# A change to a kernel

A Trainium2 kernel in raw Bass. Each change is traced through the code before it is run; then its result is given, and at the end why.

## The inputs

From the reference program:

~~~python
D_MODEL = 1024
BATCH = 1
SEQ = 2048
DEPTH = 1
CHUNK = 128
A_GROUPS = 8
A_GROUP_DIM = D_MODEL // A_GROUPS
A_WIDTH = A_GROUPS * A_GROUP_DIM
B_HEADS = 8
B_HEAD_DIM = D_MODEL // B_HEADS
B_WIDTH = B_HEADS * B_HEAD_DIM
Q_BLOCK = 128
EPS = 1e-6
IN_WIDTHS = (A_WIDTH, A_WIDTH, A_WIDTH, B_WIDTH, B_WIDTH, B_WIDTH, B_WIDTH, D_MODEL, D_MODEL)
IN_PROJ_WIDTH = sum(IN_WIDTHS)
SPLIT_POINTS = tuple(int(p) for p in np.cumsum(IN_WIDTHS)[:-1])
kernel_name = "hybrid_gmlp_stickbreaking_gated_block"
_drawn_inputs = setup_inputs
def setup_inputs(seed: int = 0) -> dict:
    key = jax.random.key(seed)
    ks = jax.random.split(key, 11)
    f32 = jnp.float32
    x = jax.random.normal(ks[0], (BATCH, SEQ, D_MODEL), f32)
    norm_in = 1.0 + 0.02 * jax.random.normal(ks[1], (DEPTH, D_MODEL), f32)
    w_in = jax.random.normal(ks[2], (DEPTH, D_MODEL, IN_PROJ_WIDTH), f32) * D_MODEL ** -0.5
    norm_v = 1.0 + 0.02 * jax.random.normal(ks[3], (DEPTH, A_WIDTH), f32)
    w_s = jax.random.normal(ks[4], (DEPTH, A_GROUPS, CHUNK, CHUNK), f32) * (0.5 * CHUNK ** -0.5)
    b_s = 1.0 + 0.02 * jax.random.normal(ks[5], (DEPTH, A_GROUPS, CHUNK), f32)
    w_o_gmlp = jax.random.normal(ks[6], (DEPTH, A_WIDTH, D_MODEL), f32) * A_WIDTH ** -0.5
    w_o_sb = jax.random.normal(ks[7], (DEPTH, B_WIDTH, D_MODEL), f32) * B_WIDTH ** -0.5
    w_out = jax.random.normal(ks[8], (DEPTH, D_MODEL, D_MODEL), f32) * D_MODEL ** -0.5
    norm_final = 1.0 + 0.02 * jax.random.normal(ks[9], (D_MODEL,), f32)
    return {"x": x, "norm_in": norm_in, "w_in": w_in, "norm_v": norm_v, "w_s": w_s,
            "b_s": b_s, "w_o_gmlp": w_o_gmlp, "w_o_sb": w_o_sb, "w_out": w_out,
            "norm_final": norm_final}
def setup_inputs(seed=0):
    import zlib
    import numpy as np
    out = dict(_drawn_inputs(seed))
    spreads = {}
    factors = {'norm_in': 5.694, 'norm_v': 8.0, 'b_s': 8.0, 'norm_final': 2.849}
    for name, (base, spread) in spreads.items():
        noise = np.random.default_rng([zlib.crc32(name.encode()), seed]).standard_normal(out[name].shape)
        drawn = base * np.exp(spread * noise) if base else spread * noise
        out[name] = __import__('jax').numpy.asarray(drawn.astype(out[name].dtype))
    for name, factor in factors.items():
        out[name] = (out[name] * factor).astype(out[name].dtype)
    return out
~~~

## The kernel

This version passes the check below. Parts that the changes do not touch are left out, as marked.

~~~python
from contextlib import ExitStack
import concourse.bass as bass
from concourse import mybir
from concourse.alu_op_type import AluOpType as ALU
ACT = mybir.ActivationFunctionType
F32 = mybir.dt.float32
F32R = mybir.dt.float32r
P = 128
D = 1024
S = 2048
KT = D // P
NT = S // P
CW = 512
NC = S // CW
HEADS = 8
GROUPS = 8
# ... lines 17 to 19 left out
WT = 2 * P
BANKS = 8
class Scope:
    def __init__(self, nc, memory, prefix):
        self.nc, self.memory, self.prefix, self.used = nc, memory, prefix, []
    def clear(self):
        self.nc.clear_and_free_semaphores(self.used)
        self.nc.all_engine_barrier()
    def sb(self, name, shape, dt=F32):
        return self.memory.enter_context(self.nc.sbuf_tensor(f"{self.prefix}_{name}", shape, dt))
    def ps(self, name, shape):
        return self.memory.enter_context(self.nc.psum_tensor(f"{self.prefix}_{name}", shape, F32))
    def sem(self, name):
        self.used.append(self.nc.alloc_semaphore(name=f"{self.prefix}_{name}"))
        return self.used[-1]
    def sems(self, name, n):
        return [self.sem(f"{name}{i}") for i in range(n)]
def wait_past(eng, sem, count):
    if not (isinstance(count, int) and count == 0):
        eng.wait_ge(sem, count)
# ... lines 40 to 43 left out
class Projection:
    def __init__(self, sc, act_hi, act_lo, banks):
        self.act_hi, self.act_lo, self.banks = act_hi, act_lo, banks
        self.stage = sc.sb("w_stage", [P, 2, KT, WT])
        self.w_hi = sc.sb("w_hi", [P, 2, KT, WT], F32R)
        self.w_lo = sc.sb("w_lo", [P, 2, KT, WT], F32R)
        self.w_loaded = sc.sems("w_loaded", 2)
        self.hi_split = sc.sems("hi_split", 2)
        self.w_ready = sc.sems("w_ready", 2)
        self.full = [sc.sems(f"full{b}_", BANKS) for b in range(2)]
        self.free = sc.sems("free", BANKS)
# ... lines 55 to 71 left out
    def multiply(self, pe, turn, b):
        pe.wait_ge(self.w_ready[b], turn + 1)
        for m in range(2):
            for c in range(NC):
                i = m * NC + c
                out, cols, ws = self.banks[i][:, :], slice(c * CW, (c + 1) * CW), slice(m * P, (m + 1) * P)
                pe.wait_ge(self.free[i], 2 * turn + b + 1)
                for k in range(KT):
                    hi, lo = self.w_hi[:, b, k, ws], self.w_lo[:, b, k, ws]
                    pe.matmul(out, hi, self.act_hi[:, k, cols], start=(k == 0), stop=False)
                    pe.matmul(out, hi, self.act_lo[:, k, cols], start=False, stop=False)
                    mm = pe.matmul(out, lo, self.act_hi[:, k, cols], start=False, stop=(k == KT - 1))
                mm.then_inc(self.full[b][i], 1)
def make_identity(pool, ident, zeroed, done):
    pool.memset(ident[:, :], 0.0).then_inc(zeroed, 1)
# ... lines 87 to 93 stand in the diff
    single = [(VA, ACT.Gelu_apprx_tanh, s["va_T"]), (Q, ACT.Copy, s["q_T"]), (K, ACT.Copy, s["k_T"]),
              (VB, ACT.Copy, s["vb_T"]), (ZB, ACT.Silu, s["zb_T"]), (GA, ACT.Sigmoid, s["ga_T"]),
              (GB, ACT.Sigmoid, s["gb_T"])]
    UZ = KT // 2
    PER = D // WT // 2
    TURNS = UZ + PER * len(single)
    with ExitStack() as memory:
        sc = Scope(nc, memory, "in")
        h_hi = sc.sb("h_hi", [P, KT, S], F32R)
        h_lo = sc.sb("h_lo", [P, KT, S], F32R)
# ... lines 104 to 110 stand in the diff
        mean_sq = sc.sb("mean_sq", [P, 2])
        inv_rms = sc.sb("inv_rms", [P, 2])
        minus_half = sc.sb("minus_half", [P, 1])
        gain_loaded, zeroed, ident_done, half_set = (
            sc.sem(n) for n in ("gain_loaded", "zeroed", "ident_done", "half_set"))
        x_loaded = sc.sems("x_loaded", 2)
        squared = sc.sems("squared", 2)
        mean_done = sc.sems("mean_done", 2)
        rms_done = sc.sems("rms_done", 2)
        scaled = sc.sems("scaled", 2)
        turned = sc.sems("turned", 2)
        hi_done = sc.sems("hi_done", 2)
        lo_done = sc.sems("lo_done", 2)
# ... lines 124 to 128 left out
        def _(sp):
# ... lines 130 to 141 left out
            with sp.Fori(1, UZ) as t:
                for b in range(2):
                    u_at, z_at = sp.snap(U + (2 * t + b) * P), sp.snap(ZA + (2 * t + b) * P)
                    pj.load(sp, t, b, [(pj.stage[:, b, :, 0:P], w_k[:, :, bass.ds(u_at, P)]),
                                       (pj.stage[:, b, :, P:WT], w_k[:, :, bass.ds(z_at, P)])])
            for n, (at, _, _) in enumerate(single):
                with sp.Fori(0, PER) as t:
# ... lines 149 to 154 stand in the diff
            make_identity(pool, ident, zeroed, ident_done)
            pool.wait_ge(half_set, 1)
            with pool.Fori(0, NT // 2) as t:
                for b in range(2):
                    pool.wait_ge(mean_done[b], t + 1)
                    pool.tensor_tensor(inv_rms[:, b:b + 1], mean_sq[:, b:b + 1], minus_half[:, :],
                                       ALU.pow).then_inc(rms_done[b], 1)
# ... lines 162 to 169 left out
        def _(act):
            def sum_squares(t, b):
                act.wait_ge(x_loaded[b], 16 * t + 16)
                act.activation(o_sb[:, 2 * b:2 * b + 2].rearrange("p a c -> p (a c)"), x_sb[:, b], ACT.Square,
                               accum_out=sq_sum[:, b:b + 1]).then_inc(squared[b], 1)
# ... lines 175 to 186 left out
            last = NT // 2 - 1
# ... lines 188 to 231 left out
        def _(dve):
            def mean(t, b):
                dve.wait_ge(squared[b], t + 1)
                dve.tensor_scalar(mean_sq[:, b:b + 1], sq_sum[:, b:b + 1], 1.0 / D, EPS, ALU.mult, ALU.add)\
                    .then_inc(mean_done[b], 1)
# ... lines 237 to 260 left out
            last = NT // 2 - 1
# ... lines 262 to 270 left out
        def _(pe):
            pe.wait_ge(ident_done, 1)
            with pe.Fori(0, NT // 2) as t:
                for b in range(2):
                    pe.wait_ge(scaled[b], t + 1)
                    pe.wait_ge(lo_done[b], t + 1)
                    for k in range(KT):
                        ins = pe.transpose(banks[2 * b + k // 4][:, (k % 4) * P:(k % 4 + 1) * P],
                                           x_sb[:, b, k * P:(k + 1) * P], ident[:, :])
                    ins.then_inc(turned[b], 1)
            for b in range(2):
                pe.wait_ge(lo_done[b], NT // 2 + 1)
# ... lines 283 to 305 stand in the diff
        w_sb = sc.sb("w_sb", [P, GROUPS, P])
        wT_hi = sc.sb("wT_hi", [P, GROUPS, P], F32R)
        wT_lo = sc.sb("wT_lo", [P, GROUPS, P], F32R)
        bias = sc.sb("bias", [P, GROUPS, P])
        gain = sc.sb("gain", [P, GROUPS])
        va = sc.sb("va", [P, 2, GROUPS, P])
        uz = sc.sb("uz", [P, 2, GROUPS, P])
# ... lines 313 to 315 left out
        squares = sc.sb("squares", [P, D])
        sq_sum, mean_sq, inv_rms = (sc.sb(n, [P, 2]) for n in ("sq_sum", "mean_sq", "inv_rms"))
        minus_half = sc.sb("minus_half", [P, 1])
# ... lines 319 to 325 stand in the diff
        m_ps = sc.ps("m_ps", [P, D])
        p_ps = [sc.ps(f"p_ps{n}", [P, CW]) for n in range(4)]
# ... lines 328 to 334 stand in the diff
                "turned", "squared", "mean_done", "rms_done", "v_hi_done", "v_lo_done", "mixed", "gained",
                "biased", "y_done", "y_hi_done", "y_lo_done"))
        va_loaded, uz_loaded, gate_loaded, stored = (
            sc.sems(n, 2) for n in ("va_loaded", "uz_loaded", "gate_loaded", "stored"))
        full, gated = sc.sem("full"), sc.sem("gated")
        block = memory.enter_context(nc.Block())
        def per_two_chunks(eng, body):
            body(0, False)
# ... lines 343 to 350 stand in the diff
                first = isinstance(tile, int) and tile < 2
                if not first:
                    sp.wait_ge(turned, tile - 1)
                sp.dma_start(va[:, b], va_n[:, :, bass.ds(at, P)]).then_inc(va_loaded[b], 16)
                if not first:
                    sp.wait_ge(y_done, tile - 1)
# ... lines 357 to 373 stand in the diff
                    ats = [snap((2 * t + b + 1) * PW + n * P) for n in range(PT)]
                    wait_past(sp, stored[b], 16 * t)
                    sp.dma_start(gate[:, b], ga_k[:, :, bass.ds(at, PW)]).then_inc(gate_loaded[b], 16)
                    if not (last and b == 1):
# ... lines 378 to 383 stand in the diff
            make_identity(pool, ident, zeroed, ident_done)
            pool.wait_ge(w_loaded, 16)
            pool.affine_select(out=w_sb[:, :, :], in_=w_sb[:, :, :], compare_op=ALU.is_ge, fill=0.0, base=0,
                               pattern=[[0, GROUPS], [-1, P]], channel_multiplier=1).then_inc(masked, 1)
            pool.wait_ge(half_set, 1)
            pool.wait_ge(bias_loaded, 16)
            with pool.Fori(0, NT // 2) as t:
                for b in range(2):
                    pool.wait_ge(mean_done, 2 * t + b + 1)
                    pool.tensor_tensor(inv_rms[:, b:b + 1], mean_sq[:, b:b + 1], minus_half[:, :],
                                       ALU.pow).then_inc(rms_done, 1)
                    pool.wait_ge(gained, 2 * t + b + 1)
                    pool.tensor_tensor(y[:, b], y[:, b], bias[:, :, :], ALU.add).then_inc(biased, 1)
        @block.scalar
        def _(act):
            def sum_squares(tile, b):
                act.wait_ge(turned, tile + 1)
                act.activation(squares[:, :], v_ps[:, :], ACT.Square,
                               accum_out=sq_sum[:, b:b + 1]).then_inc(squared, 1)
            def round_v(tile, b):
                act.wait_ge(rms_done, tile + 1)
                if not isinstance(tile, int) or tile >= 2:
                    act.wait_ge(mixed, tile - 1)
                act.activation(v_hi[:, b], v_ps[:, :], ACT.Copy, scale=inv_rms[:, b:b + 1])\
                    .then_inc(v_hi_done, 1)
            def round_y(tile, b, chunk, cb):
                act.wait_ge(y_done, tile + 1)
                if not isinstance(chunk, int) or chunk >= 2:
                    act.wait_ge(full, KT * chunk - KT)
# ... lines 413 to 423 stand in the diff
                    if not (last and b == 1):
                        nxt = PT * (chunk + 1)
                        sum_squares(nxt, 0)
# ... lines 427 to 438 left out
        def _(dve):
            def mean(tile, b):
                dve.wait_ge(squared, tile + 1)
                dve.tensor_scalar(mean_sq[:, b:b + 1], sq_sum[:, b:b + 1], 1.0 / D, EPS, ALU.mult,
                                  ALU.add).then_inc(mean_done, 1)
            def rest_v(tile, b):
                dve.wait_ge(v_hi_done, tile + 1)
                dve.scalar_tensor_tensor(v_lo[:, b], v_ps[:, :], inv_rms[:, b:b + 1],
                                         v_hi[:, b].bitcast(F32), ALU.mult, ALU.subtract).then_inc(v_lo_done, 1)
            def gain_mix(tile, b):
                dve.wait_ge(mixed, tile + 1)
                dve.tensor_tensor(y[:, b], m_ps[:, :].rearrange("p (g t) -> p g t", g=GROUPS),
                                  gain[:, :].unsqueeze(2).to_broadcast([P, GROUPS, P]), ALU.mult)\
                    .then_inc(gained, 1)
            def times_uz(tile, b, loads):
                dve.wait_ge(biased, tile + 1)
                dve.wait_ge(uz_loaded[b], 16 * loads)
                dve.tensor_tensor(y[:, b], y[:, b], uz[:, b], ALU.mult).then_inc(y_done, 1)
            def rest_y(tile, b, cb):
                dve.wait_ge(y_hi_done, tile + 1)
                dve.tensor_tensor(ya_lo[:, cb, :, b * P:(b + 1) * P], y[:, b],
                                  ya_hi[:, cb, :, b * P:(b + 1) * P].bitcast(F32), ALU.subtract)\
                    .then_inc(y_lo_done, 1)
            dve.wait_ge(w_hi_done, 1)
            dve.tensor_tensor(wT_lo[:, :, :].rearrange("p g t -> p (g t)"), m_ps[:, :],
# ... lines 464 to 476 stand in the diff
                    def apply_gate(k):
                        if k == 0:
# ... lines 479 to 507 left out
        def _(pe):
            def turn(tile, b, loads):
                pe.wait_ge(va_loaded[b], 16 * loads)
                wait_past(pe, v_lo_done, tile)
                for g in range(GROUPS):
                    ins = pe.transpose(v_ps[:, g * P:(g + 1) * P], va[:, b, g, :], ident[:, :])
                ins.then_inc(turned, 1)
            def mix(tile, b):
                pe.wait_ge(v_lo_done, tile + 1)
                wait_past(pe, gained, tile)
                for g in range(GROUPS):
# ... lines 519 to 521 left out
                    mm = pe.matmul(m_ps[:, gs], v_lo[:, b, gs], wT_hi[:, g], start=False, stop=True)
                mm.then_inc(mixed, 1)
            pe.wait_ge(ident_done, 1)
            pe.wait_ge(masked, 1)
            for g in range(GROUPS):
                ins = pe.transpose(m_ps[:, g * P:(g + 1) * P], w_sb[:, g, :], ident[:, :])
# ... lines 528 to 535 stand in the diff
                    chunk = 2 * t + b
                    def project(k):
                        if k == 0:
                            pe.wait_ge(y_lo_done, PT * chunk + PT)
                        if isinstance(chunk, int) and chunk == 0 and k % 2 == 0:
                            pe.wait_ge(wo_lo_done, k // 2 + 1)
# ... lines 542 to 544 left out
                        for j in range(KT):
                            pe.matmul(out, wo_hi[:, j, ks], ya_hi[:, b, j], start=(j == 0), stop=False)
                            pe.matmul(out, wo_hi[:, j, ks], ya_lo[:, b, j], start=False, stop=False)
                            mm = pe.matmul(out, wo_lo[:, j, ks], ya_hi[:, b, j], start=False, stop=(j == KT - 1))
# ... lines 549 to 558 left out
QT = CW // P
NSUP = NT // QT
ZW = CW
Z_BANKS = 3
# ... lines 563 to 568 left out
SPLITS = [("q", 0), ("q", 1), ("q", 2), ("k", 0), ("k", 1), ("q", 3), ("k", 2), ("k", 3)]
# ... lines 570 to 582 left out
    order = [0]
# ... lines 584 to 591 left out
def head_order(last):
# ... lines 593 to 605 left out
    order, pending = [], []
# ... lines 607 to 621 left out
    def product():
        _, sup, kt = waiting.pop(0)
# ... lines 624 to 635 left out
def places(order):
    seen = dict.fromkeys("ZWTP", 0)
    for e in order:
        kind = {"V": "T", "B": "T"}.get(e[0], e[0])
# ... lines 640 to 646 stand in the diff
    FIRST = sum(len(z_pieces(n)) for n in range(NSUP - 1))
    W_BUFS = 4
    RESTS = 4
    assert PRODUCTS % W_BUFS == 0
    with ExitStack() as memory:
        sc = Scope(nc, memory, "att")
        ident = sc.sb("ident", [P, P])
# ... lines 654 to 660 stand in the diff
        rest = [sc.sb(f"rest{n}", [P, S + 1]) for n in range(RESTS)]
        wT_hi = [sc.sb(f"wT_hi{n}", [P, CW], F32R) for n in range(W_BUFS)]
        wT_lo = [sc.sb(f"wT_lo{n}", [P, CW], F32R) for n in range(W_BUFS)]
        zb = [sc.sb(f"zb{n}", [P, CW]) for n in range(2)]
        y = [sc.sb(f"y{n}", [P, CW]) for n in range(2)]
        z_ps = [sc.ps(f"z_ps{n}", [P, ZW]) for n in range(Z_BANKS)]
        t_ps = [sc.ps(f"t_ps{n}", [P, CW]) for n in range(T_BANKS)]
# ... lines 668 to 674 stand in the diff
        scanned = sc.sem("scanned")
        weighted = sc.sem("weighted")
        turned = sc.sem("turned")
        hi_copied, lo_copied = sc.sem("hi_copied"), sc.sem("lo_copied")
        product = sc.sem("product")
        zb_loaded, y_done, stored = (sc.sems(n, 2) for n in ("zb_loaded", "y_done", "stored"))
# ... lines 681 to 696 left out
        V_READ = max(n + 1 for n, e in enumerate(kinds) if e[0] == "V")
# ... lines 698 to 716 left out
        def _(sp):
            def load_qk(h):
                row = h * P if isinstance(h, int) else sp.snap(h * P)
                if not isinstance(h, int) or h > 0:
                    sp.wait_ge(qk_done, len(SPLITS) * h)
                sp.dma_start(q_in[:, :], s["q_T"][bass.ds(row, P), :]).then_inc(qk_loaded, 16)
                sp.dma_start(k_in[:, :], s["k_T"][bass.ds(row, P), :]).then_inc(qk_loaded, 16)
            def body(h, last):
# ... lines 725 to 730 left out
                for sup in range(NSUP):
                    n = sup % 2
                    cols = slice(sup * CW, (sup + 1) * CW)
                    wait_past(sp, y_done[n], 2 * h + sup // 2)
                    sp.dma_start(zb[n][:, :], s["zb_T"][bass.ds(row, P), cols]).then_inc(zb_loaded[n], 16)
                    if sup >= 1:
                        m = (sup - 1) % 2
                        sp.wait_ge(y_done[m], 2 * h + ((sup - 1) // 2 + 1))
                        sp.dma_start(s["yb_T"][bass.ds(row, P), (sup - 1) * CW:sup * CW], y[m][:, :])\
                            .then_inc(stored[m], 16)
# ... lines 741 to 752 stand in the diff
                sp.wait_ge(stored[n], 16 * 2 * HEADS)
        @block.gpsimd
        def _(pool):
# ... lines 756 to 775 left out
        def _(act):
# ... lines 777 to 882 left out
        def _(pe):
            def logits(i, at, width, h, n):
# ... lines 885 to 892 left out
                mm = pe.matmul(out, q_lo[:, qs], k_hi[:, ks], start=False, stop=not diagonal)
                if diagonal:
                    mm = pe.matmul(z_ps[n % Z_BANKS][:, width - P:width], ident_r[:, :], mask_r[:, :],
                                   start=False, stop=True)
                mm.then_inc(z_full, 1)
            def body(h, last):
                for e, n in places(head_order(last)):
# ... lines 900 to 903 left out
                    elif e[0] == "Z":
                        sup = e[1] // QT
# ... lines 906 to 924 left out
                    elif e[0] == "P":
                        _, sup, kt = e
# ... lines 927 to 931 left out
                        ks, hi, lo = slice(kt * P, (kt + 1) * P), wT_hi[n % W_BUFS], wT_lo[n % W_BUFS]
                        pe.matmul(bank[:, c0:], v_hi[:, ks], hi[:, c0:], start=(kt == 0), stop=False)
                        pe.matmul(bank[:, c0:], v_hi[:, ks], lo[:, c0:], start=False, stop=False)
                        pe.matmul(bank[:, c0:], v_lo[:, ks], hi[:, c0:], start=False,
                                  stop=(('B', sup, kt) == b_steps(sup)[-1])).then_inc(product, 1)
            pe.wait_ge(consts, 2)
            for n, e in enumerate(early):
                if e == z_pieces(e[1] // QT)[0]:
# ... lines 940 to 950 stand in the diff
        wo_hi, wo_lo, wf_hi, wf_lo = (sc.sb(n, [P, KT, D], F32R) for n in ("wo_hi", "wo_lo", "wf_hi", "wf_lo"))
        y_in = sc.sb("y_in", [P, KT, PW])
# ... lines 953 to 970 stand in the diff
        full, gated, merged, m_hi_done, m_lo_done = (
            sc.sem(n) for n in ("full", "gated", "merged", "m_hi_done", "m_lo_done"))
        x_loaded, full_out, summed, squared, mean_done, rms_done, o_done, stored = (
# ... lines 974 to 985 stand in the diff
                return v if isinstance(v, int) else sp.snap(v)
            def load_x(c, n, tile):
# ... lines 988 to 1013 stand in the diff
        def _(pool):
            pool.memset(minus_half[:, :], -0.5).then_inc(half_set, 1)
            pool.wait_ge(half_set, 1)
            with pool.Fori(0, NPW) as c:
                for n in range(PT):
                    pool.wait_ge(mean_done[n], c + 1)
                    pool.tensor_tensor(inv_rms[:, n:n + 1], mean_sq[:, n:n + 1], minus_half[:, :],
                                       ALU.pow).then_inc(rms_done[n], 1)
        @block.scalar
        def _(act):
            def round_y(c):
                act.wait_ge(y_loaded, 16 * c + 16)
                wait_past(act, full, KT * c)
                act.activation(y_hi[:, :, :], y_in[:, :, :], ACT.Copy).then_inc(y_hi_done, 1)
            def body(c, last):
                for k in range(KT):
                    act.wait_ge(merged, KT * c + (k + 1))
                    if k == 0:
# ... lines 1032 to 1037 stand in the diff
                    act.wait_ge(summed[n], c + 1)
                    wait_past(act, stored[n], 16 * c)
                    act.activation(o_sb[:, n], x_sb[:, n], ACT.Square, accum_out=sq_sum[:, n:n + 1])\
                        .then_inc(squared[n], 1)
                for n in range(PT):
                    act.wait_ge(o_done[n], c + 1)
# ... lines 1044 to 1050 stand in the diff
            body(NPW - 1, True)
            for n in range(PT):
                act.wait_ge(stored[n], 16 * NPW)
        @block.vector
        def _(dve):
            def rest_y(c):
                dve.wait_ge(y_hi_done, c + 1)
                dve.tensor_tensor(y_lo[:, :, :], y_in[:, :, :], y_hi[:, :, :].bitcast(F32), ALU.subtract)\
                    .then_inc(y_lo_done, 1)
            def body(c, last):
                def rest_m(k):
                    dve.wait_ge(m_hi_done, KT * c + (k + 1))
                    dve.tensor_tensor(m_lo[:, k], gate[:, k], m_hi[:, k].bitcast(F32), ALU.subtract)\
                        .then_inc(m_lo_done, 1)
                dve.wait_ge(gate_loaded, 16 * c + 16)
                dve.wait_ge(pa_loaded, 16 * c + 16)
                for k in range(KT):
                    dve.wait_ge(full, KT * c + (k + 1))
                    dve.tensor_tensor(gate[:, k], p_ps[k % 4][:, 0:PW], gate[:, k], ALU.mult).then_inc(gated, 1)
                    dve.wait_ge(gated, KT * c + (k + 1))
                    dve.tensor_tensor(gate[:, k], gate[:, k], pa[:, k], ALU.add).then_inc(merged, 1)
# ... lines 1072 to 1077 stand in the diff
                    dve.wait_ge(x_loaded[n], 16 * c + 16)
                    dve.wait_ge(full_out[n], c + 1)
                    dve.tensor_tensor(x_sb[:, n], acc[n][:, :], x_sb[:, n], ALU.add).then_inc(summed[n], 1)
                    dve.wait_ge(squared[n], c + 1)
                    dve.tensor_scalar(mean_sq[:, n:n + 1], sq_sum[:, n:n + 1], 1.0 / D, EPS, ALU.mult,
                                      ALU.add).then_inc(mean_done[n], 1)
                    dve.wait_ge(rms_done[n], c + 1)
# ... lines 1085 to 1091 stand in the diff
                body(c, False)
            body(NPW - 1, True)
        @block.tensor
        def _(pe):
            def body(c):
                first = isinstance(c, int)
                pe.wait_ge(y_lo_done, c + 1)
                for k in range(KT):
                    if first and k % 2 == 0:
                        pe.wait_ge(w_lo_done, k // 2 + 1)
                    if not (first and k < 4):
                        pe.wait_ge(gated, KT * c + (k - 3))
                    out_, ks = p_ps[k % 4][:, 0:PW], slice(k * P, (k + 1) * P)
                    for j in range(KT):
                        pe.matmul(out_, wo_hi[:, j, ks], y_hi[:, j], start=(j == 0), stop=False)
# ... lines 1107 to 1137 stand in the diff
    import concourse.bacc as bacc
    from concourse.bass_utils import run_bass_kernel_spmd
    nc = bacc.Bacc("TRN2", target_bir_lowering=False, num_devices=1)
    arrays, args = {}, []
    for name in _INS:
        a = np.ascontiguousarray(inputs[name])
        arrays[f"in_{name}"] = a
        args.append(nc.dram_tensor(f"in_{name}", a.shape, mybir.dt.from_np(a.dtype), kind="ExternalInput").ap())
# ... lines 1146 to 1149 left out
~~~

## The check

Each version is built for the chip and then run in the instruction-level simulator with its race detector on. The run must end, and the outputs must be finite and agree with the reference within bounds. A version can fail by a data race, a semaphore race, a deadlock, NaN or inf, wrong values, a read of memory that it has not written, or a refusal by the build. The simulator fills memory that was never written with NaN and refuses most reads of bytes that still belong to an earlier tile.

## Change 1, to the kernel above

~~~diff
--- before.py
+++ after.py
@@ -87,7 +87,7 @@
     pool.wait_ge(zeroed, 1)
     pool.affine_select(out=ident[:, :], in_=ident[:, :], compare_op=ALU.not_equal, fill=1.0, base=0,
                        pattern=[[-1, P]], channel_multiplier=1).then_inc(done, 1)
-def norm_and_project(nc, x, norm_in, w_in, s):
+def norm_and_project(nc, x, norm_in, w_in, w_o_gmlp, s, carried):
     x_t = x.rearrange("a (t p) d -> (a t) p d", p=P)
     w_k = w_in.rearrange("a (k p) f -> p (a k) f", p=P)
     U, VA, ZA, Q, K, VB, ZB, GA, GB = (i * D for i in range(9))
@@ -104,7 +104,7 @@
         banks = [sc.ps(f"bank{i}", [P, CW]) for i in range(BANKS)]
         pj = Projection(sc, h_hi, h_lo, banks)
         o_sb = sc.sb("o_sb", [P, BANKS, CW])
-        x_sb = sc.sb("x_sb", [P, 2, D])
+        x_sb = carried.as_tiles(0)
         gain = sc.sb("gain", [P, D])
         ident = sc.sb("ident", [P, P])
         sq_sum = sc.sb("sq_sum", [P, 2])
@@ -149,6 +149,9 @@
                     for b in range(2):
                         w_at = sp.snap(at + (2 * t + b) * WT)
                         pj.load(sp, t + (UZ + n * PER), b, pj.by_rows(b, w_k, w_at))
+                if n == 0:
+                    sp.wait_ge(turned[1], NT // 2)
+                    sp.dma_start(carried.as_weights(0), w_piece(w_o_gmlp, 0)).then_inc(carried.wo_a_loaded, 16)
         @block.gpsimd
         def _(pool):
             pool.memset(minus_half[:, :], -0.5).then_inc(half_set, 1)
@@ -283,23 +286,25 @@
             with pe.Fori(0, TURNS) as t:
                 for b in range(2):
                     pj.multiply(pe, t, b)
+N_CARRIED = 3
 PW = 2 * P
 PT = PW // P
 NPW = S // PW
-def split_weight_pieces(act, dve, pieces, loaded, hi_done, lo_done):
-    for n, (stage, hi, lo) in enumerate(pieces):
-        if act is not None:
-            act.wait_ge(loaded[n % 2], 16 * (n // 2 + 1))
-            act.activation(hi, stage, ACT.Copy).then_inc(hi_done, 1)
-        if dve is not None:
-            dve.wait_ge(hi_done, n + 1)
-            dve.tensor_tensor(lo, stage, hi.bitcast(F32), ALU.subtract).then_inc(lo_done, 1)
-def gate_and_project_a(nc, norm_v, w_s, b_s, w_o_gmlp, s):
+def w_piece(w, n):
+    return w.rearrange("a (k p) f -> p (a k) f", p=P)[:, :, n * WT:(n + 1) * WT]
+def round_weights(act, pieces, n, hi_done):
+    stage, hi, _, loaded, count = pieces[n]
+    act.wait_ge(loaded, count)
+    act.activation(hi, stage, ACT.Copy).then_inc(hi_done, 1)
+def rest_weights(dve, pieces, n, hi_done, lo_done):
+    stage, hi, lo, _, _ = pieces[n]
+    dve.wait_ge(hi_done, n + 1)
+    dve.tensor_tensor(lo, stage, hi.bitcast(F32), ALU.subtract).then_inc(lo_done, 1)
+def gate_and_project_a(nc, norm_v, w_s, b_s, w_o_gmlp, s, carried):
     va_n = s["va_T"].rearrange("(g c) s -> c g s", c=P)
     uz_n = s["uz_T"].rearrange("(g c) s -> c g s", c=P)
     ga_k = s["ga_T"].rearrange("(k p) s -> p k s", p=P)
     pa_k = s["pa_T"].rearrange("(k p) s -> p k s", p=P)
-    w_k = w_o_gmlp.rearrange("a (k p) f -> p (a k) f", p=P)
     with ExitStack() as memory:
         sc = Scope(nc, memory, "a")
         ident = sc.sb("ident", [P, P])
@@ -319,7 +324,6 @@
         ya_hi = sc.sb("ya_hi", [P, 2, KT, PW], F32R)
         ya_lo = sc.sb("ya_lo", [P, 2, KT, PW], F32R)
         gate = sc.sb("gate", [P, 2, KT, PW])
-        wo_stage = sc.sb("wo_stage", [P, 2, KT, WT])
         wo_hi = sc.sb("wo_hi", [P, KT, D], F32R)
         wo_lo = sc.sb("wo_lo", [P, KT, D], F32R)
         v_ps = sc.ps("v_ps", [P, D])
@@ -328,7 +332,7 @@
         w_loaded, bias_loaded, gain_loaded, zeroed, ident_done, half_set, masked, w_turned, w_hi_done, w_done = (
             sc.sem(n) for n in ("w_loaded", "bias_loaded", "gain_loaded", "zeroed", "ident_done", "half_set",
                                 "masked", "w_turned", "w_hi_done", "w_done"))
-        wo_loaded = sc.sems("wo_loaded", 2)
+        wo_loaded = sc.sem("wo_loaded")
         wo_hi_done, wo_lo_done = sc.sem("wo_hi_done"), sc.sem("wo_lo_done")
         turned, squared, mean_done, rms_done, v_hi_done, v_lo_done, mixed, gained, biased, y_done, y_hi_done, \
             y_lo_done = (sc.sem(n) for n in (
@@ -343,8 +347,9 @@
             with eng.Fori(1, NPW // 2 - 1) as t:
                 body(t, False)
             body(NPW // 2 - 1, True)
-        wo_pieces = [(wo_stage[:, n % 2], wo_hi[:, :, n * WT:(n + 1) * WT], wo_lo[:, :, n * WT:(n + 1) * WT])
-                     for n in range(D // WT)]
+        N_WO = D // WT
+        wo_pieces = [(carried.as_weights(n % 3), wo_hi[:, :, n * WT:(n + 1) * WT], wo_lo[:, :, n * WT:(n + 1) * WT],
+                      *((wo_loaded, 16 * n) if n else (carried.wo_a_loaded, 16))) for n in range(N_WO)]
         @block.sync
         def _(sp):
             def load_tile(tile, b, at):
@@ -357,17 +362,23 @@
                 sp.dma_start(uz[:, b], uz_n[:, :, bass.ds(at, P)]).then_inc(uz_loaded[b], 16)
             def snap(x):
                 return x if isinstance(x, int) else sp.snap(x)
+            def load_wo(n):
+                if n >= 2:
+                    sp.wait_ge(wo_loaded, 16 * (n - 1))
+                if n >= 3:
+                    sp.wait_ge(wo_lo_done, n - 2)
+                sp.dma_start(wo_pieces[n][0], w_piece(w_o_gmlp, n)).then_inc(wo_loaded, 16)
+            sp.dma_start(va[:, 0], va_n[:, :, 0:P]).then_inc(va_loaded[0], 16)
             sp.dma_start(w_sb[:, :, :], w_s[0].rearrange("g t s -> t g s")).then_inc(w_loaded, 16)
-            for n in range(2):
-                load_tile(n, n, n * P)
+            sp.dma_start(va[:, 1], va_n[:, :, P:2 * P]).then_inc(va_loaded[1], 16)
             with nc.allow_non_contiguous_dma(reason="1024 gains, one to a partition"):
                 sp.dma_start(gain[:, :], norm_v[0].rearrange("(g c) -> c g", c=P)).then_inc(gain_loaded, 16)
             sp.dma_start(bias[:, :, :].rearrange("p g t -> p (g t)"),
                          b_s.rearrange("a g t -> a (g t)").to_broadcast([P, D])).then_inc(bias_loaded, 16)
-            for n, (stage, _, _) in enumerate(wo_pieces):
-                if n >= 2:
-                    sp.wait_ge(wo_lo_done, n - 1)
-                sp.dma_start(stage, w_k[:, :, n * WT:(n + 1) * WT]).then_inc(wo_loaded[n % 2], 16)
+            sp.dma_start(uz[:, 0], uz_n[:, :, 0:P]).then_inc(uz_loaded[0], 16)
+            sp.dma_start(uz[:, 1], uz_n[:, :, P:2 * P]).then_inc(uz_loaded[1], 16)
+            for n in range(1, N_WO):
+                load_wo(n)
             def body(t, last):
                 for b in range(2):
                     at = snap((2 * t + b) * PW)
@@ -378,6 +389,10 @@
                         for n in range(PT):
                             load_tile(PT * (2 * t + b + 1) + n, n, ats[n])
             per_two_chunks(sp, body)
+            sp.wait_ge(wo_lo_done, N_WO)
+            for n, name in enumerate(("q_T", "k_T")):
+                sp.dma_start(carried.buffer[n][:, :], s[name][0:P, :]).then_inc(carried.q_k_loaded, 16)
+            sp.dma_start(carried.buffer[2][:, :], s["vb_T"][0:P, :]).then_inc(carried.v_loaded, 16)
         @block.gpsimd
         def _(pool):
             pool.memset(minus_half[:, :], -0.5).then_inc(half_set, 1)
@@ -413,11 +428,15 @@
                 act.activation(ya_hi[:, cb, :, b * P:(b + 1) * P], y[:, b], ACT.Copy).then_inc(y_hi_done, 1)
             act.wait_ge(w_turned, 1)
             act.activation(wT_hi[:, :, :].rearrange("p g t -> p (g t)"), m_ps[:, :], ACT.Copy).then_inc(w_hi_done, 1)
-            for n in range(PT):
-                sum_squares(n, n)
-                round_v(n, n)
-                round_y(n, n, 0, 0)
-            split_weight_pieces(act, None, wo_pieces, wo_loaded, wo_hi_done, None)
+            sum_squares(0, 0)
+            round_v(0, 0)
+            round_weights(act, wo_pieces, 0, wo_hi_done)
+            sum_squares(1, 1)
+            round_v(1, 1)
+            round_y(0, 0, 0, 0)
+            round_y(1, 1, 0, 0)
+            for n in range(1, N_WO):
+                round_weights(act, wo_pieces, n, wo_hi_done)
             def body(t, last):
                 for b in range(2):
                     chunk = 2 * t + b
@@ -464,13 +483,19 @@
                               wT_hi[:, :, :].rearrange("p g t -> p (g t)").bitcast(F32), ALU.subtract)\
                 .then_inc(w_done, 1)
             dve.wait_ge(gain_loaded, 16)
-            for n in range(PT):
-                mean(n, n)
-                rest_v(n, n)
-                gain_mix(n, n)
-                times_uz(n, n, 1)
-                rest_y(n, n, 0)
-            split_weight_pieces(None, dve, wo_pieces, None, wo_hi_done, wo_lo_done)
+            mean(0, 0)
+            rest_v(0, 0)
+            rest_weights(dve, wo_pieces, 0, wo_hi_done, wo_lo_done)
+            mean(1, 1)
+            rest_v(1, 1)
+            gain_mix(0, 0)
+            times_uz(0, 0, 1)
+            rest_y(0, 0, 0)
+            gain_mix(1, 1)
+            times_uz(1, 1, 1)
+            rest_y(1, 1, 0)
+            for n in range(1, N_WO):
+                rest_weights(dve, wo_pieces, n, wo_hi_done, wo_lo_done)
             def body(t, last):
                 for b in range(2):
                     chunk = 2 * t + b
@@ -528,8 +553,8 @@
             ins.then_inc(w_turned, 1)
             turn(0, 0, 1)
             pe.wait_ge(w_done, 1)
+            turn(1, 1, 1)
             mix(0, 0)
-            turn(1, 1, 1)
             mix(1, 1)
             def body(t, last):
                 for b in range(2):
@@ -640,7 +665,7 @@
         yield e, seen.get(kind)
         if kind in seen:
             seen[kind] += 1
-def attention(nc, s):
+def attention(nc, w_o_sb, s, carried):
     PIECES = sum(len(z_pieces(n)) for n in range(NSUP))
     PRODUCTS = sum(len(b_steps(n)) for n in range(NSUP))
     STEPS = NT // QT + PRODUCTS
@@ -654,7 +679,7 @@
         ident_r = sc.sb("ident_r", [P, P], F32R)
         mask = sc.sb("mask", [P, P])
         mask_r = sc.sb("mask_r", [P, P], F32R)
-        q_in, k_in, v_in = (sc.sb(n, [P, S]) for n in ("q_in", "k_in", "v_in"))
+        q_in, k_in, v_in = carried.buffer
         q_hi, q_lo, k_hi, k_lo = (sc.sb(n, [P, S], F32R) for n in ("q_hi", "q_lo", "k_hi", "k_lo"))
         v_hi, v_lo = (sc.sb(n, [P, S], F32R) for n in ("v_hi", "v_lo"))
         slot = [sc.sb(f"slot{n}", [P, (n + 1) * P]) for n in range(NT)]
@@ -668,7 +693,7 @@
         y_ps = [sc.ps(f"y_ps{n}", [P, CW]) for n in range(Y_BANKS)]
         zeroed, ident_done, mask_zeroed, mask_done, consts, ones_set = (
             sc.sem(n) for n in ("zeroed", "ident_done", "mask_zeroed", "mask_done", "consts", "ones_set"))
-        qk_loaded, v_loaded = sc.sem("qk_loaded"), sc.sem("v_loaded")
+        qk_loaded, v_loaded = carried.q_k_loaded, carried.v_loaded
         qk_hi, qk_done = sc.sem("qk_hi"), sc.sem("qk_done")
         z_full = sc.sem("z_full")
         z_read = sc.sem("z_read")
@@ -741,12 +766,15 @@
                     if sup == 0 and not last:
                         sp.wait_ge(turned, STEPS * h + V_READ)
                         sp.dma_start(v_in[:, :], s["vb_T"][bass.ds(nxt, P), :]).then_inc(v_loaded, 16)
+                    if sup == 0 and last:
+                        sp.wait_ge(qk_done, len(SPLITS) * HEADS)
+                        sp.wait_ge(turned, STEPS * h + V_READ)
+                        for n in range(N_CARRIED):
+                            sp.dma_start(carried.as_weights(n), w_piece(w_o_sb, n)).then_inc(carried.wo_b_loaded, 16)
             def store_last(h):
                 row = h * P if isinstance(h, int) else sp.snap(h * P)
                 sp.wait_ge(y_done[1], 2 * h + 2)
                 sp.dma_start(s["yb_T"][bass.ds(row, P), (NSUP - 1) * CW:], y[1][:, :]).then_inc(stored[1], 16)
-            load_qk(0)
-            sp.dma_start(v_in[:, :], s["vb_T"][0:P, :]).then_inc(v_loaded, 16)
             per_head(sp, body)
             store_last(HEADS - 1)
             for n in range(2):
@@ -940,11 +968,10 @@
                     pe.wait_ge(qk_done, splits_for(e[1] // QT))
                 logits(*e[1:], 0, n)
             per_head(pe, body)
-def merge_and_project_out(nc, x, w_o_sb, w_out, norm_final, out, s):
+def merge_and_project_out(nc, x, w_o_sb, w_out, norm_final, out, s, carried):
     x_t = x.rearrange("a (t p) d -> (a t) p d", p=P)
     out_t = out.rearrange("a (t p) d -> (a t) p d", p=P)
     yb_k, gb_k, pa_k = (s[n].rearrange("(k p) s -> p k s", p=P) for n in ("yb_T", "gb_T", "pa_T"))
-    wo_k, wf_k = (w.rearrange("a (k p) f -> p (a k) f", p=P) for w in (w_o_sb, w_out))
     HALVES = D // CW
     with ExitStack() as memory:
         sc = Scope(nc, memory, "b")
@@ -953,18 +980,18 @@
         y_hi = sc.sb("y_hi", [P, KT, PW], F32R)
         y_lo = sc.sb("y_lo", [P, KT, PW], F32R)
         gate = sc.sb("gate", [P, KT, PW])
-        pa = sc.sb("pa", [P, KT, PW])
+        pa = carried.as_weights(2)
         m_hi = sc.sb("m_hi", [P, KT, PW], F32R)
         m_lo = sc.sb("m_lo", [P, KT, PW], F32R)
-        x_sb = sc.sb("x_sb", [P, PT, D])
-        o_sb = sc.sb("o_sb", [P, PT, D])
+        x_sb = carried.as_tiles(0)
+        o_sb = carried.as_tiles(1)
         gain = sc.sb("gain", [P, D])
         sq_sum, mean_sq, inv_rms = (sc.sb(n, [P, PT]) for n in ("sq_sum", "mean_sq", "inv_rms"))
         minus_half = sc.sb("minus_half", [P, 1])
         p_ps = [sc.ps(f"p_ps{n}", [P, CW]) for n in range(4)]
         acc = [sc.ps(f"acc{n}", [P, D]) for n in range(PT)]
         gain_loaded, half_set = sc.sem("gain_loaded"), sc.sem("half_set")
-        w_loaded = sc.sems("w_loaded", 2)
+        w_loaded = sc.sem("w_loaded")
         w_hi_done, w_lo_done = sc.sem("w_hi_done"), sc.sem("w_lo_done")
         y_loaded, gate_loaded, pa_loaded = (sc.sem(n) for n in ("y_loaded", "gate_loaded", "pa_loaded"))
         y_hi_done, y_lo_done = sc.sem("y_hi_done"), sc.sem("y_lo_done")
@@ -974,12 +1001,14 @@
             sc.sems(n, PT) for n in ("x_loaded", "full_out", "summed", "squared", "mean_done", "rms_done",
                                      "o_done", "stored"))
         block = memory.enter_context(nc.Block())
-        stages = [t[:, :, :].rearrange("p a d -> p (a d)").rearrange("p (k f) -> p k f", k=KT) for t in (x_sb, o_sb)]
-        w_pieces_ = [(stages[n % 2], hi[:, :, m * WT:(m + 1) * WT], lo[:, :, m * WT:(m + 1) * WT])
-                     for n, (hi, lo, m) in enumerate([(wo_hi, wo_lo, m) for m in range(D // WT)] +
-                                                     [(wf_hi, wf_lo, m) for m in range(D // WT)])]
-        sources = [(w, m) for w in (wo_k, wf_k) for m in range(D // WT)]
-        N_PIECES = len(sources)
+        N_WO = D // WT
+        buffer_of = [*range(N_CARRIED), *((n - N_CARRIED) % 2 for n in range(N_CARRIED, 2 * N_WO))]
+        pieces = []
+        for n in range(2 * N_WO):
+            hi, lo = (wo_hi, wo_lo) if n < N_WO else (wf_hi, wf_lo)
+            cols = slice(n % N_WO * WT, (n % N_WO + 1) * WT)
+            loaded = (w_loaded, 16 * (n + 1 - N_CARRIED)) if n >= N_CARRIED else (carried.wo_b_loaded, 16 * N_CARRIED)
+            pieces.append((carried.as_weights(buffer_of[n]), hi[:, :, cols], lo[:, :, cols], *loaded))
         @block.sync
         def _(sp):
             def snap(v):
@@ -988,26 +1017,38 @@
                 wait_past(sp, o_done[n], c)
                 sp.dma_start(x_sb[:, n], x_t[bass.ds(tile, 1)].rearrange("a p d -> p (a d)"))\
                     .then_inc(x_loaded[n], 16)
-            def load_chunk(c, at):
+            def load_y(c, at):
                 wait_past(sp, y_lo_done, c)
                 sp.dma_start(y_in[:, :, :], yb_k[:, :, bass.ds(at, PW)]).then_inc(y_loaded, 16)
+            def load_gate(c, at):
                 wait_past(sp, m_lo_done, KT * c)
                 sp.dma_start(gate[:, :, :], gb_k[:, :, bass.ds(at, PW)]).then_inc(gate_loaded, 16)
+            def load_pa(c, at):
                 wait_past(sp, merged, KT * c)
                 sp.dma_start(pa[:, :, :], pa_k[:, :, bass.ds(at, PW)]).then_inc(pa_loaded, 16)
-            for n, (w, m) in enumerate(sources):
-                if n >= 2:
-                    sp.wait_ge(w_lo_done, n - 1)
-                sp.dma_start(stages[n % 2], w[:, :, m * WT:(m + 1) * WT]).then_inc(w_loaded[n % 2], 16)
-                if n == 0:
-                    load_chunk(0, 0)
+            def load_weights(n):
+                if n > N_CARRIED:
+                    sp.wait_ge(w_loaded, 16 * (n - N_CARRIED))
+                before = max(m for m in range(n) if buffer_of[m] == buffer_of[n])
+                sp.wait_ge(w_lo_done, before + 1)
+                sp.dma_start(pieces[n][0], w_piece(w_o_sb if n < N_WO else w_out, n % N_WO))\
+                    .then_inc(w_loaded, 16)
+            load_y(0, 0)
+            load_weights(N_CARRIED)
+            load_gate(0, 0)
+            sp.wait_ge(w_lo_done, N_CARRIED)
+            load_pa(0, 0)
+            for n in range(N_WO, 2 * N_WO):
+                load_weights(n)
             sp.dma_start(gain[:, :], norm_final.unsqueeze(0).to_broadcast([P, D])).then_inc(gain_loaded, 16)
-            sp.wait_ge(w_lo_done, N_PIECES)
+            sp.wait_ge(w_lo_done, 2 * N_WO)
             for n in range(PT):
                 load_x(0, n, n)
             with sp.Fori(1, NPW) as c:
                 at, tiles = snap(c * PW), [snap(PT * c + n) for n in range(PT)]
-                load_chunk(c, at)
+                load_y(c, at)
+                load_gate(c, at)
+                load_pa(c, at)
                 for n in range(PT):
                     load_x(c, n, tiles[n])
         @block.gpsimd
@@ -1032,6 +1073,10 @@
                         for n in range(PT):
                             wait_past(act, full_out[n], c)
                     act.activation(m_hi[:, k], gate[:, k], ACT.Copy).then_inc(m_hi_done, 1)
+                if isinstance(c, int) and c == 0:
+                    for n in range(N_WO, 2 * N_WO):
+                        round_weights(act, pieces, n, w_hi_done)
+                    act.wait_ge(w_lo_done, 2 * N_WO)
                 if not last:
                     round_y(c + 1)
                 for n in range(PT):
@@ -1044,7 +1089,8 @@
                     act.dma_start(out_t[bass.ds(PT * c + n, 1)].rearrange("a p d -> p (a d)"), o_sb[:, n])\
                         .then_inc(stored[n], 16)
             round_y(0)
-            split_weight_pieces(act, None, w_pieces_, w_loaded, w_hi_done, None)
+            for n in range(N_WO):
+                round_weights(act, pieces, n, w_hi_done)
             body(0, False)
             with act.Fori(1, NPW - 1) as c:
                 body(c, False)
@@ -1072,6 +1118,9 @@
                     if k >= 1:
                         rest_m(k - 1)
                 rest_m(KT - 1)
+                if isinstance(c, int) and c == 0:
+                    for n in range(N_WO, 2 * N_WO):
+                        rest_weights(dve, pieces, n, w_hi_done, w_lo_done)
                 if not last:
                     rest_y(c + 1)
                 for n in range(PT):
@@ -1085,7 +1134,8 @@
                     dve.scalar_tensor_tensor(o_sb[:, n], x_sb[:, n], inv_rms[:, n:n + 1], gain[:, :],
                                              ALU.mult, ALU.mult).then_inc(o_done[n], 1)
             rest_y(0)
-            split_weight_pieces(None, dve, w_pieces_, None, w_hi_done, w_lo_done)
+            for n in range(N_WO):
+                rest_weights(dve, pieces, n, w_hi_done, w_lo_done)
             dve.wait_ge(gain_loaded, 16)
             body(0, False)
             with dve.Fori(1, NPW - 1) as c:
@@ -1107,31 +1157,52 @@
                         pe.matmul(out_, wo_hi[:, j, ks], y_lo[:, j], start=False, stop=False)
                         mm = pe.matmul(out_, wo_lo[:, j, ks], y_hi[:, j], start=False, stop=(j == KT - 1))
                     mm.then_inc(full, 1)
-                for n in range(PT):
-                    ts = slice(n * P, (n + 1) * P)
-                    wait_past(pe, summed[n], c)
-                    for half in range(HALVES):
-                        cols = slice(half * CW, (half + 1) * CW)
-                        for k in range(KT):
-                            if (n, half) == (0, 0):
-                                pe.wait_ge(m_lo_done, KT * c + (k + 1))
-                                if first and k == 0:
-                                    pe.wait_ge(w_lo_done, N_PIECES - 2)
-                            if first and (n, half, k) == (0, 1, 0):
-                                pe.wait_ge(w_lo_done, N_PIECES)
-                            pe.matmul(acc[n][:, cols], m_hi[:, k, ts], wf_hi[:, k, cols], start=(k == 0), stop=False)
-                            pe.matmul(acc[n][:, cols], m_hi[:, k, ts], wf_lo[:, k, cols], start=False, stop=False)
-                            mm = pe.matmul(acc[n][:, cols], m_lo[:, k, ts], wf_hi[:, k, cols], start=False,
-                                           stop=(k == KT - 1))
-                    mm.then_inc(full_out[n], 1)
+                order = [(n, half) for half in range(HALVES) for n in range(PT)] if first else \
+                    [(n, half) for n in range(PT) for half in range(HALVES)]
+                for n, half in order:
+                    if half == 0:
+                        wait_past(pe, summed[n], c)
+                    if first and n == 0:
+                        pe.wait_ge(w_lo_done, N_WO + (half + 1) * N_WO // HALVES)
+                    ts, cols = slice(n * P, (n + 1) * P), slice(half * CW, (half + 1) * CW)
+                    for k in range(KT):
+                        if (n, half) == (0, 0):
+                            pe.wait_ge(m_lo_done, KT * c + (k + 1))
+                        pe.matmul(acc[n][:, cols], m_hi[:, k, ts], wf_hi[:, k, cols], start=(k == 0), stop=False)
+                        pe.matmul(acc[n][:, cols], m_hi[:, k, ts], wf_lo[:, k, cols], start=False, stop=False)
+                        mm = pe.matmul(acc[n][:, cols], m_lo[:, k, ts], wf_hi[:, k, cols], start=False,
+                                       stop=(k == KT - 1))
+                    if half == HALVES - 1:
+                        mm.then_inc(full_out[n], 1)
             turns_from_first(pe, NPW, body)
+class Carried:
+    def __init__(self, sc):
+        self.sc = sc
+        self.buffer = []
+        self.wo_a_loaded = sc.sem("wo_a_loaded")
+        self.q_k_loaded = sc.sem("q_k_loaded")
+        self.v_loaded = sc.sem("v_loaded")
+        self.wo_b_loaded = sc.sem("wo_b_loaded")
+    def add(self):
+        self.buffer.append(self.sc.sb(f"buffer{len(self.buffer)}", [P, S]))
+    def as_tiles(self, n):
+        return self.buffer[n][:, :].rearrange("p (t d) -> p t d", t=2)
+    def as_weights(self, n):
+        return self.buffer[n][:, :].rearrange("p (k f) -> p k f", k=KT)
 def hybrid_block(nc, x, norm_in, w_in, norm_v, w_s, b_s, w_o_gmlp, w_o_sb, w_out, norm_final, out):
     s = {n: nc.dram_tensor(n, [D, S], F32, kind="Internal").ap()
          for n in ("uz_T", "va_T", "q_T", "k_T", "vb_T", "zb_T", "ga_T", "gb_T", "pa_T", "yb_T")}
-    norm_and_project(nc, x, norm_in, w_in, s)
-    gate_and_project_a(nc, norm_v, w_s, b_s, w_o_gmlp, s)
-    attention(nc, s)
-    merge_and_project_out(nc, x, w_o_sb, w_out, norm_final, out, s)
+    with ExitStack() as memory:
+        sc = Scope(nc, memory, "carried")
+        carried = Carried(sc)
+        carried.add()
+        norm_and_project(nc, x, norm_in, w_in, w_o_gmlp, s, carried)
+        carried.add()
+        carried.add()
+        gate_and_project_a(nc, norm_v, w_s, b_s, w_o_gmlp, s, carried)
+        attention(nc, w_o_sb, s, carried)
+        merge_and_project_out(nc, x, w_o_sb, w_out, norm_final, out, s, carried)
+        sc.clear()
 _INS = ["x", "norm_in", "w_in", "norm_v", "w_s", "b_s", "w_o_gmlp", "w_o_sb", "w_out", "norm_final"]
 def kernel(**inputs):
     import numpy as np
~~~

### Trace

1. Hunks in order.
- `norm_and_project`: `x_sb` becomes `carried.as_tiles(0)`. After the `n == 0` loads, sp waits `turned[1]` and loads piece 0 of `w_o_gmlp` into buffer 0 (`wo_a_loaded`).
- `split_weight_pieces` becomes `w_piece`, `round_weights` and `rest_weights`.
- Phase a: `wo_stage` goes, `wo_loaded` becomes one semaphore, and `wo_pieces` rotates over buffers 0, 1, 2. The sp load order changes and q/k/v loads are appended.
- Phase a act, dve, pe: the first two tiles are re-interleaved, with weight piece 0 between them and `turn(1, 1, 1)` ahead of `mix(0, 0)`.
- Attention: `q_in`, `k_in`, `v_in` are the carried buffers, head 0 loads are removed, and in the last head three `w_o_sb` pieces are loaded (`wo_b_loaded`).
- Phase b: `pa`, `x_sb`, `o_sb` are carried buffers, weights 4..7 are split inside `body(0)`, and the PE order changes for the first turn.
- `Carried` and `hybrid_block`: allocation and final clear.

2. Does the DMA into buffer 0 overtake readers of `x_sb` in the first phase? sp runs `sp.wait_ge(turned[1], NT // 2)`, value 8, the last odd tile. `turned` rises on the last transpose of a tile, and the Trainium skill (TensorE: Matmul & The Clock Gate) says matmuls complete in program order, so the even tile is covered as well. The transposes waited for `scaled[b]`. The code that raises `scaled` is left out. Shape: `[P, S]` viewed as `[P, 8, 256]` against `w_piece` `[P, 8, 256]`. Nothing printed contradicts the order.

3. Space in phase a: 16 KiB of `wo_stage` goes, and 24 KiB of buffers live across it. Printed tiles: ident 0.5, w_sb/wT_hi/wT_lo/bias 16, va/uz 16, squares 4, ya_hi/ya_lo/gate 48, wo_hi/wo_lo 64, buffers 24, about 172.5 KiB. Lines 313 to 315 are left out; v_hi, v_lo and y at 8 KiB each would give 196.5, below 208. Attention swaps 24 KiB for 24, and phase b swaps `pa`, `x_sb`, `o_sb` (24 KiB) for the same amount.

4. `load_wo` by hand. n=1: no wait, buffer 1, `wo_loaded` goes to 16. n=2: waits 16, buffer 2, goes to 32. n=3: waits 32 and `wo_lo_done >= 1`, buffer 0, goes to 48. The pieces' counts are 16, 32, 48, and piece 0 uses `wo_a_loaded` at 16. Each DMA is issued only once the one before it has fully counted, so no count is ambiguous.

5. Phase a start on the engines, in program order.
- pe: identity, transposes of `w_sb`, `w_turned`; `turn(0, 0, 1)`; waits `w_done`; `turn(1, 1, 1)`, which waits `v_lo_done >= 1`; `mix(0, 0)`, which waits `v_lo_done >= 1`; `mix(1, 1)`, which waits `v_lo_done >= 2` and `gained >= 1`.
- act: `wT_hi`; `sum_squares(0)` waits `turned >= 1`; `round_v(0)` waits `rms_done >= 1`; weights 0; `sum_squares(1)` waits `turned >= 2`; `round_v(1)` waits `rms_done >= 2`; then `round_y(0)`, `round_y(1)`.
- dve: `wT_lo`; gain; `mean(0)`; `rest_v(0)`; weights 0; `mean(1)` waits `squared >= 2`; `rest_v(1)` waits `v_hi_done >= 2`; only then `gain_mix(0)`, which raises `gained` to 1.
- pool, whose loop is printed and lies outside every hunk: t=0, b=0 waits `mean_done >= 1`, does the pow, raises `rms_done` to 1, then `pool.wait_ge(gained, 2 * t + b + 1)` = 1, and the bias add. Only then does b=1 wait `mean_done >= 2` and raise `rms_done` to 2.

6. Is the first part reachable? `turned` 1, `squared` 1, `mean_done` 1, `rms_done` 1, `v_hi_done` 1, `v_lo_done` 1. pe turns tile 1, `turned` 2; act waits `wo_a_loaded` 16, rounds piece 0, `squared` 2; dve `mean(1)` makes `mean_done` 2. pe runs `mix(0)`, `mixed` 1. pool has passed its pow for tile 0 and waits for `gained >= 1`.

7. Who can raise `gained` now? Only `gain_mix`, with `.then_inc(gained, 1)`. dve stands at `rest_v(1, 1)`: `dve.wait_ge(v_hi_done, tile + 1)`, value 2. `v_hi_done` 2 comes from act's `round_v(1, 1)`, which waits `rms_done >= 2`. `rms_done` 2 comes from pool's pow for b=1, which sits behind the wait for `gained >= 1`. That needs `gain_mix(0, 0)`, placed on dve after `rest_v(1, 1)`. The cycle is dve, act, pool, dve.

8. Could another increment break it? `rms_done` in scope "a" is raised only by the pool loop and `gained` only by `gain_mix`; the dve loop body that may also call it comes later in the same queue. In the old order `gain_mix(0)` came before `mean(1)`, so pool moved on. The cycle does not depend on timing: each engine blocks on its own program order. pe stops at `mix(1, 1)` on `v_lo_done >= 2`, and sp stays behind `wo_lo_done` or `y_done` counts that never come.

9. Remaining places, briefly. Phase b weights: `buffer_of` is [0,1,2,0,1,0,1,0]. n=3 waits `w_lo_done >= 1`; n=4 waits `w_loaded` 16 and 2; n=5 waits 32 and 4; n=6 waits 48 and 5; n=7 waits 64 and 6. `load_pa` into buffer 2 follows `w_lo_done >= 3`. `x_sb` and `o_sb` follow `w_lo_done >= 8`, on sp and on act. pe waits 6 for columns 0..511 and 8 for the rest, which matches pieces 4,5 and 6,7. `wo_b_loaded` is waited only at 48, the full count of three DMAs. The q/k/v loads at the end of phase a follow `wo_lo_done >= 4`; the waits on them in attention are left out. No second fault appears there.

10. Weighing: everything before the second tile of phase a can run, and no race was found ahead of it. The cycle of step 7 is certain on every schedule and comes before any output exists. The forecast is that the run stops there, with act waiting for `rms_done` 2, dve for `v_hi_done` 2 and pool for `gained` 1.

Verdict before the run: it deadlocks (chance of passing: 2 in 100).

### Result

The version deadlocked.

~~~text
DeadlockException: Deadlock detected!
simulate(): machine quiescent with 16 timeline(s) still parked — deadlock:
  Core 0: DVE waits for ACT, ACT waits for PL, PL waits for DVE.
  The program has branches, so an instruction said to be still to come may never run.
  Core 0: DVE is stuck at I-2959 (TensorScalarPtr, kernel.py:465): a_v_hi_done (Sem121) is 1
~~~

## Trying a fix

Step 7 found it: the message's DVE, ACT, PL ring, with `a_v_hi_done` at 1, is `rest_v(1, 1)` waiting for 2. Pool must compute both first powers before awaiting `gained`. Likewise in phase b, `dve.wait_ge(gain_loaded, 16)` blocks `w_lo_done` 5, which `load_weights(6)` awaits before gain's load.

~~~diff
--- before.py
+++ after.py
@@ -403,11 +403,19 @@
             pool.wait_ge(half_set, 1)
             pool.wait_ge(bias_loaded, 16)
-            with pool.Fori(0, NT // 2) as t:
+            def invert(tile, b):
+                pool.wait_ge(mean_done, tile + 1)
+                pool.tensor_tensor(inv_rms[:, b:b + 1], mean_sq[:, b:b + 1], minus_half[:, :],
+                                   ALU.pow).then_inc(rms_done, 1)
+            def add_bias(tile, b):
+                pool.wait_ge(gained, tile + 1)
+                pool.tensor_tensor(y[:, b], y[:, b], bias[:, :, :], ALU.add).then_inc(biased, 1)
+            for b in range(2):
+                invert(b, b)
+            for b in range(2):
+                add_bias(b, b)
+            with pool.Fori(1, NT // 2) as t:
                 for b in range(2):
-                    pool.wait_ge(mean_done, 2 * t + b + 1)
-                    pool.tensor_tensor(inv_rms[:, b:b + 1], mean_sq[:, b:b + 1], minus_half[:, :],
-                                       ALU.pow).then_inc(rms_done, 1)
-                    pool.wait_ge(gained, 2 * t + b + 1)
-                    pool.tensor_tensor(y[:, b], y[:, b], bias[:, :, :], ALU.add).then_inc(biased, 1)
+                    invert(2 * t + b, b)
+                    add_bias(2 * t + b, b)
         @block.scalar
         def _(act):
@@ -1039,7 +1047,7 @@
             sp.wait_ge(w_lo_done, N_CARRIED)
             load_pa(0, 0)
+            sp.dma_start(gain[:, :], norm_final.unsqueeze(0).to_broadcast([P, D])).then_inc(gain_loaded, 16)
             for n in range(N_WO, 2 * N_WO):
                 load_weights(n)
-            sp.dma_start(gain[:, :], norm_final.unsqueeze(0).to_broadcast([P, D])).then_inc(gain_loaded, 16)
             sp.wait_ge(w_lo_done, 2 * N_WO)
             for n in range(PT):
~~~

Pool raises `rms_done` to 2 from `mean_done` alone, so `round_v(1, 1)`, `rest_v(1, 1)` and then `gain_mix(0, 0)` can run; later tiles keep their order and counts. Loading `norm_final` before weights 4 to 7 lets dve reach the `rest_weights` that free their buffers. No space is added, and `gain` shares no buffer. The remaining risk is the left-out attention waits and a race beyond the old stop. A pass is likely. Chance of passing: 83 in 100.

The patched version passed the check.

The pass bears out both hunks together; neither was run alone, the second cycle was never reached in a run, and the patched version was not run on a chip. It cures the fault and keeps the change's order on dve, act and pe. "Pool must compute both first powers" is too strong: `gain_mix(0, 0)` could instead stand before `mean(1, 1)` on dve, giving up part of the interleaving.

## Why change 1 failed

The rule comes from the code: a queue blocked on a wait cannot reach its later increment, so queues in a ring never move when each waits for an increment that only the next one can make and that stands behind the next one's own wait. Before the change, dve ran `gain_mix(0, 0)` ahead of `mean(1, 1)`, which matched Pool's order. In phase b the same rule binds sp's DMAs: before the change all the splits stood ahead of dve's wait for `gain_loaded`. A chip would hang too, since neither ring depends on timing.

The trace in hindsight. The forecast of a deadlock was right; step 7 decided it, with step 8 ruling out any other increment. Step 9 is false where it says "No second fault appears there": its own counts show `load_weights(6)` waiting for `w_lo_done` 5, which lies behind dve's wait for `gain_loaded`. By the code that is a second certain deadlock, hidden by the first and absent from the patched version because the gain load moved ahead. Step 3 rested on guessed sizes for `v_hi`, `v_lo` and `y`, and step 2 on the left-out raiser of `scaled`. The pass shows that the tiles fit and that the check finds no race there.

To carry over. When a change interleaves two tiles on some engines, check the unchanged loop of every other engine in the handshake for the old order. When work that raises a semaphore moves past a wait, check whether the instruction or DMA that meets this wait is queued behind a wait for that semaphore, as the gain load was queued behind loads that need the moved weight splits.
